# A change to a kernel

A Trainium2 kernel in raw Bass. Each change is traced through the code before it is run; then its result is given, and at the end why.

## The inputs

From the reference program:

~~~python
D_MODEL = 1024
BATCH = 1
SEQ = 256
DEPTH = 1
GRID_W = 64
WIN_H = 8
WIN_W = 16
NA_HEADS = 8
NA_HEAD_DIM = 64
NA_WIDTH = NA_HEADS * NA_HEAD_DIM
SG_GROUPS = 4
SG_GROUP_DIM = 128
SG_WIDTH = SG_GROUPS * SG_GROUP_DIM
SG_CHUNK = 128
IN_COLS = 3 * NA_WIDTH + 2 * SG_WIDTH + 2 * D_MODEL
PEER_HEADS = 8
PEER_N_KEYS = 128
PEER_N_EXPERTS = PEER_N_KEYS * PEER_N_KEYS
PEER_KEY_DIM = 256
PEER_HALF = PEER_KEY_DIM // 2
PEER_TOPK = 16
PEER_BLOCK = 128
DN_ALPHA = (2 * DEPTH) ** 0.25
DN_BETA = (8 * DEPTH) ** -0.25
LN_EPS = 1e-5
kernel_name = "hybrid_natten_sgu_peer_deepnorm"
_drawn_inputs = setup_inputs
def setup_inputs(seed: int = 0) -> dict:
    key = jax.random.key(seed)
    ks = jax.random.split(key, 20)
    f32 = jnp.float32
    nrm = lambda k, shp, sc: jax.random.normal(k, shp, f32) * sc
    L = DEPTH
    return {
        "x": nrm(ks[0], (BATCH, SEQ, D_MODEL), 1.0),
        "w_in": nrm(ks[1], (L, D_MODEL, IN_COLS), D_MODEL ** -0.5),
        "na_rpb": nrm(ks[2], (L, NA_HEADS, 2 * WIN_H - 1, 2 * WIN_W - 1), 0.1),
        "sg_norm_g": 1.0 + nrm(ks[3], (L, SG_WIDTH), 0.02),
        "sg_norm_b": nrm(ks[4], (L, SG_WIDTH), 0.02),
        "sg_spatial_w": nrm(ks[5], (L, SG_GROUPS, SG_CHUNK, SG_CHUNK), SG_CHUNK ** -0.5),
        "sg_spatial_b": 1.0 + nrm(ks[6], (L, SG_GROUPS, SG_CHUNK), 0.02),
        "w_branch_na": nrm(ks[7], (L, NA_WIDTH, D_MODEL), NA_WIDTH ** -0.5),
        "w_branch_sg": nrm(ks[8], (L, SG_WIDTH, D_MODEL), SG_WIDTH ** -0.5),
        "w_out": nrm(ks[9], (L, D_MODEL, D_MODEL), DN_BETA * D_MODEL ** -0.5),
        "ln1_g": 1.0 + nrm(ks[10], (L, D_MODEL), 0.02),
        "ln1_b": nrm(ks[11], (L, D_MODEL), 0.02),
        "peer_wq": nrm(ks[12], (L, D_MODEL, PEER_HEADS * PEER_KEY_DIM), D_MODEL ** -0.5),
        "peer_subkeys1": nrm(ks[13], (L, PEER_N_KEYS, PEER_HALF), PEER_HALF ** -0.5),
        "peer_subkeys2": nrm(ks[14], (L, PEER_N_KEYS, PEER_HALF), PEER_HALF ** -0.5),
        "peer_u": nrm(ks[15], (L, PEER_N_EXPERTS, D_MODEL), D_MODEL ** -0.5),
        "peer_v": nrm(ks[16], (L, PEER_N_EXPERTS, D_MODEL), DN_BETA),
        "ln2_g": 1.0 + nrm(ks[17], (L, D_MODEL), 0.02),
        "ln2_b": nrm(ks[18], (L, D_MODEL), 0.02),
    }
def setup_inputs(seed=0):
    import zlib
    import numpy as np
    out = dict(_drawn_inputs(seed))
    spreads = {}
    factors = {'na_rpb': 2.869,
     'sg_norm_g': 3.716,
     'sg_norm_b': 3.712,
     'sg_spatial_b': 3.512,
     'ln2_g': 2.87,
     'ln2_b': 2.903}
    for name, (base, spread) in spreads.items():
        noise = np.random.default_rng([zlib.crc32(name.encode()), seed]).standard_normal(out[name].shape)
        drawn = base * np.exp(spread * noise) if base else spread * noise
        out[name] = __import__('jax').numpy.asarray(drawn.astype(out[name].dtype))
    for name, factor in factors.items():
        out[name] = (out[name] * factor).astype(out[name].dtype)
    return out
~~~

## The kernel

This version passes the check below. Parts that the changes do not touch are left out, as marked.

~~~python
import math
import concourse.bass as bass
from concourse import mybir
F32 = mybir.dt.float32
F32R = mybir.dt.float32r
U32 = mybir.dt.uint32
ALU = mybir.AluOpType
ACT = mybir.ActivationFunctionType
AX_X = mybir.AxisListType.X
P = 128
D = 1024
T = 256
TB = T // P
KD = D // P
HEADS, DH = 8, 64
# ... lines 16 to 20 left out
KW = W5 // P
# ... lines 22 to 24 left out
TOPK = 16
# ... lines 26 to 33 left out
NPRE = 44
GROUP = 4
ROUNDS = (NB - NPRE) // GROUP
# ... lines 37 to 42 left out
FILLS = 24
FILL_BLOCK = NB - FILLS
ZEROS = 512
STARTING = 15
# ... lines 47 to 53 stand in the diff
JOBS = []
for _c, _n in enumerate(CHUNKS):
    if _n in ("na", "sg"):
        JOBS += [(_n + "0", [2 * _c]), (_n + "1", [2 * _c + 1])]
    else:
        JOBS.append((_n, [2 * _c, 2 * _c + 1]))
JOB = {n: j for j, (n, _) in enumerate(JOBS)}
JOB_OF_HC = {h: j for j, (_, hs) in enumerate(JOBS) for h in hs}
LAST_HC = {j: hs[-1] for j, (_, hs) in enumerate(JOBS)}
# ... lines 63 to 69 stand in the diff
PICKS_AT = {HC["w1"]: [0, 1], HC["w1"] + 1: [2], HC["w2"] + 1: [3, 4], HC["w3"]: [5]}
ROUTE_AT = {HC["w2"]: 0, HC["w3"] + 1: 1}
PICKED = 6
BATCHES = ((0, 1, 0, 1), (1, 2, 0, 1), (0, 2, 1, 2), (0, 2, 2, 4), (0, 2, 4, 6), (0, 2, 6, 8))
# ... lines 74 to 88 left out
def splits_by(cost):
    return int((NPRE - 2) * cost / ALL_COST + 1e-6)
EXP_AFTER = [min(NPRE, 3 + splits_by(batch_costs(n) + pick_costs(6 * BATCHES[n][3]) - pick_costs(6 * BATCHES[n - 1][3])))
# ... lines 92 to 96 left out
def hybrid_block(nc, x, w_in, na_rpb, sg_norm_g, sg_norm_b, sg_spatial_w, sg_spatial_b, w_branch_na,
# ... lines 98 to 103 left out
    ident = sb("ident", [P, P], 0)
    iota = sb("iota", [P, P], 512)
    act_hi = sb("act_hi", [P, KD, T], 1 * K1, F32R)
    act_lo = sb("act_lo", [P, KD, T], 9 * K1, F32R)
    xres = sb("xres", [P, TB, D], 17 * K1)
    w_raw = sb("w_raw", [P, 2, 2 * KW * W5], 25 * K1)
    w_hi = sb("w_hi", [P, 2, KW, W5], 57 * K1, F32R)
    w_lo = sb("w_lo", [P, 2, KW, W5], 73 * K1, F32R)
    qT = sb("qT", [P, KW, T], 89 * K1)
    kT = sb("kT", [P, KW, T], 93 * K1)
# ... lines 114 to 156 left out
    uT_hi = sb("uT_hi", [P, 4, KD, P], 169 * K1, F32R)
    uT_lo = sb("uT_lo", [P, 4, KD, P], 185 * K1, F32R)
# ... lines 159 to 184 left out
    ln1bT = small[:, 96:104]
    ps = nc.psum_tensor("ps", [P, 8, 512], F32).__enter__()
    weights = nc.dram_tensor("expert_weights", (NB * P, T), F32)
    table = weights.ap()
# ... lines 189 to 200 stand in the diff
             "ysgT_lo_done", "merged_sum", "mrg_hi_done", "mrg_lo_done", "ln_var", "ln_std", "shift_ready", "first_normed", "second_normed", "x1T_done", "scaled", "x1_ready", "ln1T_in",
             "act_hi_done", "act_lo_done", "pq_first", "pqT_first", "key_scores", "sc_copied", "soft_in", "soft_exp", "route_done",
             "zero_set", "zeroed", "scattered0", "scattered1", "g_in0", "g_in1", "g_in2", "g_in3",
             "g_fill_in0", "g_fill_in1", "g_fill_in2", "g_fill_in3", "fill_hid", "fill_done",
             "u_in0", "u_in1", "u_in2", "u_in3", "v_in0", "v_in1", "v_in2", "v_in3", "u_read", "u_turned", "uT_hi_done", "uT_lo_done", "v_hi_done",
             "v_lo_done", "a_done", "act_done", "hid_done", "hid_m", "hid_h", "y_first", "y_half", "y_done", "out_ready",
# ... lines 207 to 215 left out
        def wait(self, n=None):
# ... lines 217 to 219 left out
    def chunk_source(n):
        if n in COL0:
            return w_in[0, :, COL0[n]:COL0[n] + W5].rearrange("(p k) n -> p k n", p=P)
        if n in ("na", "sg"):
            w = w_branch_na if n == "na" else w_branch_sg
            return w[0].rearrange("(k p) n -> p k n", p=P)
        c = int(n[1]) * W5
        if n[0] == "w":
            return peer_wq[0, :, c:c + W5].rearrange("(p k) n -> p k n", p=P)
        return w_out[0, :, c:c + W5].rearrange("(k p) n -> p k n", p=P)
    def half_source(hc):
        c = hc // 2
        raw = w_raw[:, c % 2, :]
        if CHUNKS[c] in ("na", "sg"):
            return raw.rearrange("p (k n) -> p k n", k=KW)[:, :, (hc % 2) * W5:(hc % 2 + 1) * W5]
        return raw.rearrange("p (k n) -> p k n", k=KD)[:, (hc % 2) * KW:(hc % 2 + 1) * KW, :]
# ... lines 236 to 238 left out
    def _(sp):
# ... lines 240 to 246 left out
        for c, n in enumerate(CHUNKS):
            if c >= 2:
                sp.wait_ge(s["w_lo_done"], 2 * (c - 1))
            dst = w_raw[:, c % 2, :].rearrange("p (k n) -> p k n", k=KW if n in ("na", "sg") else KD)
            if c == 0:
                sp.dma_start(dst[:, 0:KW // 2, :], chunk_source(n)[:, 0:KW // 2, :]).then_inc(s["w_first"], 16)
# ... lines 253 to 262 stand in the diff
            if c == 2:
                sp.dma_start(bsT, sg_spatial_b[0].rearrange("g p -> p g"),
                             allow_slow_non_contiguous=True).then_inc(s["bs_in"], 16)
                sp.dma_start(sgn_g[:], sg_norm_g[0:1, :].broadcast_to([P, W5])).then_inc(s["sgn_in"], 16)
# ... lines 267 to 269 left out
            if c == 5:
                sp.dma_start(ln1g[:], ln1_g[0:1, :].broadcast_to([P, D])).then_inc(s["ln1_in"], 16)
                sp.dma_start(ln1b[:], ln1_b[0:1, :].broadcast_to([P, D])).then_inc(s["ln1_in"], 16)
                sp.dma_start(ln1gT, ln1_g[0].rearrange("(p k) -> p k", k=KD)).then_inc(s["ln1T_in"], 16)
                sp.dma_start(ln1bT, ln1_b[0].rearrange("(p k) -> p k", k=KD)).then_inc(s["ln1T_in"], 16)
        def load_u(b, slot):
            sp.dma_start(u_raw[:, slot, :], u_dram[bass.ds(b * P, P), :]).then_inc(s[f"u_in{slot}"], 16)
        def load_u_squares(b, slot):
            rows = u_dram[bass.ds(b * P, P), :].rearrange("(c i) (a m) -> a i c m", c=NQ, a=NQ)
            for a in range(NQ):
                sp.dma_start(u_raw[a * Q:(a + 1) * Q, slot, :].rearrange("p (c m) -> p c m", c=NQ), rows[a]) \
                    .then_inc(s[f"u_in{slot}"], 16)
        def load_v(b, slot):
            sp.dma_start(v_raw[:, slot, :], v_dram[bass.ds(b * P, P), :]).then_inc(s[f"v_in{slot}"], 16)
        def load_g_second(b, slot):
            sp.dma_start(g_in[:, slot, P:T], table[bass.ds(b * P, P), P:T]).then_inc(s[f"g_in{slot}"], 16)
# ... lines 286 to 289 left out
        def load_g(b, slot):
            sp.dma_start(g_in[:, slot, :], table[bass.ds(b * P, P), :]).then_inc(s[f"g_in{slot}"], 16)
        sp.wait_ge(s["mrg_lo_done"], 2)
        for n in range(2):
            load_u(block_of(n), n)
        for n in range(2, NPRE):
            sp.wait_ge(s["u_read"], n - 1)
            load_u(block_of(n), n % 2)
        sp.wait_ge(s["u_read"], NPRE - 1)
        load_u(block_of(NPRE), 0)
        sp.wait_ge(s["u_read"], NPRE)
        for k in range(1, GROUP):
            load_u_squares(block_of(NPRE + k), k)
        def next_round(j, r):
            b = CYCLE * GROUP * j + block_of(NPRE + GROUP * (r + 1))
            if r < 2:
                sp.wait_ge(s["u_read"], 2 * j + (NPRE + r + 1))
# ... lines 307 to 357 left out
        for n, (b, c, w) in enumerate(OUT_PARTS):
            sp.wait_ge(s["out_ready"], n + 1)
            sp.dma_start(out[0, b * P:(b + 1) * P, c:c + w], xres[:, b, c:c + w]).then_inc(s["stored"], 16)
        sp.wait_ge(s["stored"], 16 * len(OUT_PARTS))
    @block.gpsimd
    def _(pool):
        pool.memset(ident[:], 0.0).then_inc(s["pool_done"], 1)
# ... lines 365 to 385 left out
        pool.wait_ge(s["w_in1"], 16)
# ... lines 387 to 412 left out
        for t, h, k0, k1 in ORDER:
            for n, (t0, t1, h0, h1) in enumerate(BATCHES):
                if h == h0 and t == t0 and k0 == 0:
                    pool.wait_ge(s["route_done"], n + 1)
            if h and k0 == 0:
                pool.wait_ge(s[f"scattered{t}"], 16 * TOPK * h)
            for k in range(h * TOPK + k0, h * TOPK + k1):
                pool.indirect_dma_start(
                    out=table_cells, out_offset=bass.IndirectOffsetOnAxis(ap=cell[:, t, k:k + 1], axis=0),
                    in_=gw[:, t, k:k + 1], in_offset=None, compute_op=ALU.add) \
# ... lines 423 to 433 stand in the diff
            act.wait_ge(s["tp_done"], 6)
            act.activation(skT[:].rearrange("p a b -> p (a b)"), ps[:, 5, 0:2 * P], ACT.Copy) \
                .then_inc(s["tp_copied"], 1)
        def free_acc(ins, j):
            ins.then_inc(s[f"acc_free{j % 2}"], 1)
        def evacuate(j):
            name = JOBS[j][0]
            a = acc(j)
            act.wait_ge(s["w_used"], LAST_HC[j] + 1)
            if name in ("q", "k", "v"):
                dst = {"q": qT, "k": kT, "v": v_sb}[name]
                free_acc(act.activation(dst[:].rearrange("p a b -> p (a b)"), a, ACT.Copy), j)
            elif name[0] == "g":
                i = j - JOB["ga0"]
                dst = gates[:, 4 * i:4 * i + 4, :].rearrange("p a b -> p (a b)")
                free_acc(act.activation(dst, a, ACT.Tanh, scale=0.5), j)
            elif name in ("sv", "su"):
                dst = sv_sb if name == "sv" else su_sb
                free_acc(act.activation(dst[:].rearrange("p a b -> p (a b)"), a, ACT.Gelu_apprx_tanh), j)
            elif name in ("w0", "w1", "w2", "w3"):
# ... lines 454 to 457 left out
                free_acc(act.activation(pqT[:, i % 2, m0:KW].rearrange("p a b -> p (a b)"), a[:, m0 * T:KW * T],
                                        ACT.Copy), j)
        def attention_exp(h):
            act.wait_ge(s["max_done"], h + 1)
            for b in range(TB):
                act.activation(prob[:, h % 2, b, :], prob[:, h % 2, b, :], ACT.Exp,
                               bias=rmax[:, 2 * (h % 2) + b:2 * (h % 2) + b + 1],
                               accum_out=rsum[:, 2 * (h % 2) + b:2 * (h % 2) + b + 1]).then_inc(s["exp_done"], 1)
        def copy_probT(h):
# ... lines 467 to 469 left out
            act.activation(probT[:, h % 2].rearrange("p a b -> p (a b)"), ps[:, 5, :], ACT.Copy) \
                .then_inc(s["probT_copied"], 1)
        def yna_split(pair):
            act.wait_ge(s["pv_done"], 2 * pair + 2)
            act.activation(yna_hi[:, pair, :], ps[:, 6, 0:T], ACT.Copy).then_inc(s["yna_hi_done"], 1)
        def ysg_split(b):
            act.wait_ge(s["ysgT_done"], b + 1)
            act.activation(ysgT_hi[:, 2 * b:2 * b + 2, :].rearrange("p a b -> p (a b)"), ps[:, 7, :],
                           ACT.Copy).then_inc(s["ysgT_hi_done"], 1)
# ... lines 479 to 482 left out
        def first_query():
            act.wait_ge(s["pq_first"], 1)
            act.activation(pqT[:, 0, 0:2].rearrange("p a b -> p (a b)"), acc(JOB["w0"])[:, 0:2 * T], ACT.Copy) \
                .then_inc(s["pqT_first"], 1)
        def copy_scores(h0, h1):
            act.wait_ge(s["key_scores"], h1)
            act.activation(sc[:, h0:h1].rearrange("p a b c d -> p (a b c d)"),
                           ps[:, 4 + h0 % 2:5 + (h1 - 1) % 2, :].rearrange("p a b -> p (a b)"),
                           ACT.Copy).then_inc(s["sc_copied"], 1)
        def round_uT(read, banks, dst):
            act.wait_ge(s["u_read"], read + 1)
            act.activation(dst.rearrange("p a b -> p (a b)"), ps[:, banks:banks + 2, :].rearrange("p a b -> p (a b)"),
                           ACT.Copy).then_inc(s["uT_hi_done"], 1)
# ... lines 496 to 500 left out
        for hc in range(NHC + 2):
            if hc < NHC:
                c = hc // 2
                if hc == 0:
# ... lines 505 to 518 stand in the diff
            if ROUTE_AT.get(hc) == 0:
                route_exp(0)
            for j in range(len(JOBS)):
                if LAST_HC[j] == hc - 1 and not JOBS[j][0].startswith(("na", "sg", "o")):
                    evacuate(j)
# ... lines 524 to 531 stand in the diff
                yna_split((h - 4) // 2)
            if hc == HC["sv"] + 2:
                sqrt_var(0, TB)
            for b in range(2):
                if hc == YSGT0 + 2 * b + 1:
                    ysg_split(b)
            if hc in (HC["na"] + 2, HC["na"] + 3):
                i = hc - HC["na"] - 2
                act.wait_ge(s["merged_sum"], i + 1)
                act.activation(mrg_hi[:, 4 * i:4 * i + 4, :].rearrange("p a b -> p (a b)"),
                               gates[:, 4 * i:4 * i + 4, :].rearrange("p a b -> p (a b)"), ACT.Copy,
# ... lines 543 to 547 left out
            if hc == HC["w0"]:
                sqrt_var(1, TB)
                act.wait_ge(s["shift_ready"], 1)
                act.activation(xres[:, 1, :], xres[:, 1, :], ACT.Identity, bias=shift, scale=rstd[:, 1:2]) \
                    .then_inc(s["second_normed"], 1)
                act.wait_ge(s["ln1T_in"], 32)
                for k in range(KD):
                    act.wait_ge(s["tp_done"], 6 + k // 2 + 1)
                    act.activation(x1T[:, k, :], ps[:, 4 + k // 2, k % 2 * T:(k % 2 + 1) * T], ACT.Identity,
                                   bias=ln1bT[:, k:k + 1], scale=ln1gT[:, k:k + 1]).then_inc(s["x1T_done"], 1)
            if HC["w0"] + 3 <= hc and (hc - HC["w0"] - 3) % 2 == 0 and (hc - HC["w0"] - 3) // 2 < 4:
                i = (hc - HC["w0"] - 3) // 2
# ... lines 560 to 562 left out
        def gelu(n, bank, b):
            act.wait_ge(s["a_done"], n + 1)
            act.activation(H[:, bass.ds(b * T, T)], ps[:, bank, 0:T], ACT.Gelu_apprx_tanh) \
                .then_inc(s["act_done"], 1)
        def round_turned(turned, banks, slot):
            act.wait_ge(s["u_turned"], turned)
            act.activation(uT_hi[:, slot].rearrange("p a b -> p (a b)"),
                           ps[:, banks:banks + 2, :].rearrange("p a b -> p (a b)"),
                           ACT.Copy).then_inc(s["uT_hi_done"], 1)
        for n in range(NPRE):
            if n + 2 <= NPRE:
                round_uT(n + 2, 6 - 4 * (n % 2), uT_hi[:, (n + 2) % 4])
                for batch, after in enumerate(EXP_AFTER, EARLY):
                    if after == n + 2:
                        route_exp(batch)
            else:
                round_turned(1, turned_into(0, 1), 1)
            gelu(n, n % 2, block_of(n))
        def main_step(j, r, k, tail):
            turned = sum(TURNS) * j + TURNED[r]
            if k < 2:
                round_turned(turned + (k + 2), turned_into(r, k + 2), k + 2)
            elif not tail:
                if k == 3:
                    round_turned(sum(TURNS) * j + (sum(TURNS) + 1 if r == 2 else TURNED[r + 1] + 1),
                                 turned_into((r + 1) % CYCLE, 1), 1)
                elif r == 1:
                    round_turned(sum(TURNS) * j + TURNED[2], turned_into(r, 0), 0)
                else:
                    round_uT(2 * j + (NPRE + (r + 2) // 2), 6, uT_hi[:, 0])
            n = GROUP * r + NPRE + k
            gelu(CYCLE * GROUP * j + n, 4 + k % 2, CYCLE * GROUP * j + block_of(n))
        def round_v(m, k, landed):
            act.wait_ge(s[f"v_in{k}"], landed)
            for d in range(2):
                act.activation(v_hi[:, k, d * 512:(d + 1) * 512], v_raw[:, k, d * 512:(d + 1) * 512],
                               ACT.Copy).then_inc(s["v_hi_done"], 1)
# ... lines 600 to 612 left out
                round_v(BODY * i + k, k, 16 * i + (16 * (FILLS // GROUP) + 16))
        for t in range(TB):
            act.wait_ge(s["ln_var"], 2 * TB + t + 1)
            act.activation(rstd[:, t:t + 1], mv[:, 2 * t + 1:2 * t + 2], ACT.Sqrt, bias=eps).then_inc(s["ln_std"], 1)
# ... lines 617 to 628 stand in the diff
            ch.wait()
            for t in range(TB):
                dve.bn_aggr(mv[:, 2 * t:2 * t + 2], stats[:, 12 * t:12 * t + 6 * parts]).then_inc(s["ln_var"], 1)
        def normed(n, src, g, b, dst, done, gb_in, parts):
            dve.wait_ge(gb_in, 32)
            dve.wait_ge(s["ln_var"], TB * (n + 1))
            for t in range(TB):
                ch.step(dve.scalar_tensor_tensor(dst[:, t, :], src[:, t, :], mv[:, 2 * t:2 * t + 1], g[:],
                                                 ALU.subtract, ALU.mult))
# ... lines 638 to 641 left out
                for _, c, w in [p for p in parts if p[0] == t]:
                    dve.scalar_tensor_tensor(dst[:, t, c:c + w], dst[:, t, c:c + w], rstd[:, t:t + 1], b[:, c:c + w],
                                             ALU.mult, ALU.add).then_inc(done, 1)
        def logits(h):
# ... lines 646 to 649 left out
            dve.scalar_tensor_tensor(prob[:, h % 2], ps[:, 4, :].rearrange("p (b k) -> p b k", b=TB), DH ** -0.5,
# ... lines 651 to 665 left out
        def yna_split(pair):
            dve.wait_ge(s["yna_hi_done"], pair + 1)
            dve.tensor_tensor(yna_lo[:, pair, :], ps[:, 6, 0:T], yna_hi[:, pair, :].bitcast(F32),
                              ALU.subtract).then_inc(s["yna_lo_done"], 1)
        def gate_spatial(b):
            dve.wait_ge(s["bs_in"], 16)
            dve.wait_ge(s["acc_free%d" % (JOB["su"] % 2)], JOB["su"] // 2 + 1)
            dve.wait_ge(s["mix_done"], b + 1)
            for g in range(GROUPS):
                dve.scalar_tensor_tensor(ysg[:, b, g * P:(g + 1) * P], ps[:, 7, g * P:(g + 1) * P],
                                         bsT[:, g:g + 1], su_sb[:, b, g * P:(g + 1) * P],
                                         ALU.add, ALU.mult).then_inc(s["ysg_done"], 1)
        def ysg_split(b):
            dve.wait_ge(s["ysgT_hi_done"], b + 1)
            hi = ysgT_hi[:, 2 * b:2 * b + 2, :].rearrange("p a b -> p (a b)").bitcast(F32)
            dve.tensor_tensor(ysgT_lo[:, 2 * b:2 * b + 2, :].rearrange("p a b -> p (a b)"),
                              ps[:, 7, :], hi, ALU.subtract).then_inc(s["ysgT_lo_done"], 1)
        def merge(j):
            name = JOBS[j][0]
            dve.wait_ge(s["w_used"], LAST_HC[j] + 1)
# ... lines 686 to 688 left out
            if name[:2] == "sg":
                dve.wait_ge(s[f"acc_free{(JOB['gb1']) % 2}"], JOB["gb1"] // 2 + 1)
                dve.wait_ge(s[f"acc_free{(JOB['gb0']) % 2}"], JOB["gb0"] // 2 + 1)
                dve.scalar_tensor_tensor(gb, gb, 1.0, acc(j), ALU.add, ALU.mult) \
                    .then_inc(s[f"acc_free{j % 2}"], 1)
            else:
                dve.scalar_tensor_tensor(ga, ga, 1.0, acc(j), ALU.add, ALU.mult) \
                    .then_inc(s[f"acc_free{j % 2}"], 1)
                dve.wait_ge(s[f"acc_free{j % 2}"], j // 2 + 1)
                dve.tensor_tensor(ga, ga, gb, ALU.add).then_inc(s["merged_sum"], 1)
        def rest_merged(i):
            dve.wait_ge(s["mrg_hi_done"], i + 1)
            hi = mrg_hi[:, 4 * i:4 * i + 4, :].rearrange("p a b -> p (a b)").bitcast(F32)
            dve.scalar_tensor_tensor(mrg_lo[:, 4 * i:4 * i + 4, :].rearrange("p a b -> p (a b)"),
                                     gates[:, 4 * i:4 * i + 4, :].rearrange("p a b -> p (a b)"), 0.5, hi,
                                     ALU.mult, ALU.subtract).then_inc(s["mrg_lo_done"], 1)
        def residual(i):
            j = JOB["o0"] + i
            for t in range(TB):
                if i == 1 and t == 0:
                    dve.wait_ge(s["o1_first"], 1)
                else:
                    dve.wait_ge(s["w_used"], LAST_HC[j] + 1)
                cols = xres[:, t, i * W5:(i + 1) * W5]
                ins = dve.scalar_tensor_tensor(cols, cols, ALPHA, acc(j)[:, t * W5:(t + 1) * W5], ALU.mult, ALU.add)
                if t == 0:
                    ins.then_inc(s["residual"], 1)
                    dve.wait_ge(s["residual"], i + 1)
                else:
                    ins.then_inc(s[f"acc_free{j % 2}"], 1)
                    dve.wait_ge(s[f"acc_free{j % 2}"], j // 2 + 1)
                row_stats(xres, t, i)
        def complete_rows(t):
            if t == 0:
                dve.wait_ge(s["ln1_in"], 32)
                dve.wait_ge(s["second_normed"], 1)
                dve.wait_ge(s["tp_done"], 10)
            dve.tensor_tensor(xres[:, t, :], xres[:, t, :], ln1g[:], ALU.mult).then_inc(s["scaled"], 1)
            dve.wait_ge(s["scaled"], t + 1)
            dve.tensor_tensor(xres[:, t, :], xres[:, t, :], ln1b[:], ALU.add).then_inc(s["x1_ready"], 1)
# ... lines 729 to 737 left out
        def pick(n):
# ... lines 739 to 742 left out
            else:
                ch.wait()
                c = cand[:, t, :]
                first, second = topv[:, t, h, 0, :], topv[:, t, h, 1, :]
# ... lines 747 to 762 left out
        def route(batch, spent):
# ... lines 764 to 766 left out
            ks = slice(hs.start * TOPK, hs.stop * TOPK)
# ... lines 768 to 771 left out
            dve.tensor_tensor(g4, cv[:, ts, hs, :], best, ALU.subtract).then_inc(s["soft_in"], 1)
# ... lines 773 to 784 left out
            rows, columns = (chalff[:, f, ts, hs, :].rearrange("p t h k -> p t (h k)") for f in range(2))
# ... lines 786 to 788 left out
            ch.step(dve.tensor_tensor(columns, columns, beyond, ALU.add))
            ch.step(dve.tensor_scalar(rows, rows, 1.0, 0.0, ALU.subtract, ALU.max))
            ch.wait()
            for t in range(t0, t1):
                for f, dst in enumerate((e1f, e2f)):
# ... lines 794 to 805 left out
                    ch.step(dve.tensor_reduce(dst[:, t, ks], same, AX_X, ALU.add))
                    spent = pre_split(spent, step)
            ch.wait()
            ch.step(dve.scalar_tensor_tensor(ids[:, ts, ks], e1f[:, ts, ks], float(NK), e2f[:, ts, ks], ALU.mult, ALU.add))
            ch.wait()
            for t in range(t0, t1):
                ch.step(dve.tensor_scalar(cell[:, t, ks], ids[:, t, ks], float(T), column[:, t:t + 1],
# ... lines 813 to 824 left out
        for hc in range(NHC + 2):
            if hc < NHC:
                if hc == 0:
# ... lines 828 to 835 stand in the diff
            if hc in (HC["na"] + 2, HC["na"] + 3):
                rest_merged(hc - HC["na"] - 2)
            for j in range(len(JOBS)):
                if LAST_HC[j] == hc - 1:
                    if JOBS[j][0].startswith(("na", "sg")):
                        merge(j)
                    elif JOBS[j][0].startswith("o"):
                        residual(j - JOB["o0"])
            h = hc - ATT0 - 1
            if 0 <= h < HEADS:
                logits(h)
            if 0 <= h - 1 < HEADS:
                normalise(h - 1)
            if h - 4 >= 1 and (h - 4) % 2 == 1 and h - 4 < HEADS:
                yna_split((h - 4) // 2)
            if hc == HC["sv"] + 2:
                dve.wait_ge(s["acc_free%d" % (JOB["sv"] % 2)], JOB["sv"] // 2 + 1)
# ... lines 853 to 855 left out
            if hc == HC["sv"] + 3:
# ... lines 857 to 862 left out
            if hc == HC["w0"]:
# ... lines 864 to 869 left out
                dve.tensor_scalar(xres[:, 0, :], xres[:, 0, :], mv[:, 0:1], rstd[:, 0:1], ALU.subtract,
                                  ALU.mult).then_inc(s["first_normed"], 1)
                for g in range(4):
                    hi = act_hi[:, 2 * g:2 * g + 2, :]
                    dve.wait_ge(s["x1T_done"], 2 * g + 2)
                    dve.tensor_copy(hi, x1T[:, 2 * g:2 * g + 2, :]).then_inc(s["act_hi_done"], 1)
                    dve.wait_ge(s["act_hi_done"], 4 + g + 1)
                    dve.tensor_tensor(act_lo[:, 2 * g:2 * g + 2, :], x1T[:, 2 * g:2 * g + 2, :], hi.bitcast(F32),
                                      ALU.subtract).then_inc(s["act_lo_done"], 1)
# ... lines 879 to 881 left out
            if HC["w0"] < hc <= HC["w0"] + TB:
                complete_rows(hc - HC["w0"] - 1)
# ... lines 884 to 892 left out
                spent = pre_split(spent, PICK_COST[n % 3])
            spent = route(batch, spent)
        def turn(n, r, slot, landed):
# ... lines 896 to 905 stand in the diff
                for k in range(1, GROUP):
                    before = 8 * NPRE if k == 1 else 0
                    turn(n + k, r, k, 16 * NQ * CYCLE * j + (before + 16 * NQ * (r + 1)))
# ... lines 909 to 912 left out
                if r == 1:
                    turn(n + GROUP, 2, 0, (2 + NQ) * 16 * j + (8 * NPRE + (2 + NQ) * 16))
# ... lines 915 to 921 left out
        dve.wait_ge(s["act_done"], NB)
# ... lines 923 to 925 left out
        def rest_v(m, slot):
            for d in range(2):
                dve.wait_ge(s["v_hi_done"], 2 * m + d + 1)
                dve.tensor_tensor(v_lo[:, slot, d * 512:(d + 1) * 512], v_raw[:, slot, d * 512:(d + 1) * 512],
                                  v_hi[:, slot, d * 512:(d + 1) * 512].bitcast(F32),
                                  ALU.subtract).then_inc(s["v_lo_done"], 1)
        def hidden(m, b, place, landed, head, second):
            c = P if second else 0
            slot = place
# ... lines 935 to 940 left out
            dve.tensor_copy(hid_hi[:, slot, c:T], cells).then_inc(s["hid_h"], 1)
            dve.wait_ge(s["hid_h"], m + 1)
            dve.tensor_tensor(hid_lo[:, slot, c:T], cells, hid_hi[:, slot, c:T].bitcast(F32),
                              ALU.subtract).then_inc(s["hid_done"], 1)
# ... lines 945 to 950 left out
        dve.wait_ge(s["act_done"], NPRE // 2 + BODY)
# ... lines 952 to 955 left out
        dve.wait_ge(s["act_done"], NB)
# ... lines 957 to 961 left out
        def second_residual(t, c, w):
# ... lines 963 to 966 left out
            for q in range(c // 512, (c + w) // 512):
                row_stats(xres, t, q)
# ... lines 969 to 971 left out
        def centre(t):
            dve.wait_ge(s["ln_var"], 2 * TB + t + 1)
            ch.step(dve.scalar_tensor_tensor(xres[:, t, :], xres[:, t, :], mv[:, 2 * t:2 * t + 1], ln2g[:],
                                             ALU.subtract, ALU.mult))
        def scale(t):
# ... lines 977 to 979 left out
            for _, c, w in [p for p in OUT_PARTS if p[0] == t]:
                dve.scalar_tensor_tensor(xres[:, t, c:c + w], xres[:, t, c:c + w], rstd[:, t:t + 1], ln2b[:, c:c + w],
# ... lines 982 to 997 left out
    def _(pe):
        pe.wait_ge(s["ident_ready"], 3)
        def columns(ap, k):
            return ap.rearrange("p (c k) -> p c k", k=KD)[:, :, k]
        def transpose_rows(ready, wait_free):
            for t, g in ((t, g) for t in range(TB) for g in range(4)):
                if g == 0:
                    if t == 0:
                        wait_free()
                    pe.wait_ge(*ready[t])
                for k in range(2):
                    ins = pe.transpose(ps[:, 4 + g, k * T + t * P:k * T + (t + 1) * P],
                                       columns(xres[:, t, :], 2 * g + k), ident[:])
                if t == TB - 1:
                    ins.then_inc(s["tp_done"], 1)
        def keep_busy(turns):
# ... lines 1014 to 1022 stand in the diff
            ins.then_inc(s["tp_done"], 1)
            pe.wait_ge(s["sk_in"], 32)
            for f in range(2):
                ins = pe.transpose(ps[:, 5, f * P:(f + 1) * P], sk_raw[:, f, :], ident[:])
# ... lines 1027 to 1032 stand in the diff
                pe.wait_ge(s["logit_done"], h)
            p0 = DH * (h % 2)
            for b in range(TB):
                ins = pe.matmul(ps[:, 4, b * T:(b + 1) * T], qT[p0:p0 + DH, h // 2, b * P:(b + 1) * P],
                                kT[p0:p0 + DH, h // 2, :], start=True, stop=True)
            ins.then_inc(s["score_done"], 1)
        def transpose_probs(h):
# ... lines 1040 to 1042 left out
            for kb in range(TB):
                for b in range(TB):
                    ins = pe.transpose(ps[:, 5, kb * T + b * P:kb * T + (b + 1) * P],
                                       prob[:, h % 2, b, kb * P:(kb + 1) * P], ident[:])
            ins.then_inc(s["probT_done"], 1)
        def times_v(h):
            pe.wait_ge(s["probT_copied"], h + 1)
            pe.wait_ge(s["acc_free0"], 2)
# ... lines 1051 to 1053 left out
            for kb in range(TB):
                ins = pe.matmul(ps[p0:p0 + DH, 6, 0:T], v_sb[:, kb, h * DH:(h + 1) * DH], probT[:, h % 2, kb, :],
                                start=(kb == 0), stop=(kb == TB - 1))
            ins.then_inc(s["pv_done"], 1)
        def mix(b):
# ... lines 1059 to 1061 left out
            for g in range(GROUPS):
                ins = pe.matmul(ps[:, 7, g * P:(g + 1) * P], wsT[:, g, :], sv_sb[:, b, g * P:(g + 1) * P],
                                start=True, stop=True)
            ins.then_inc(s["mix_done"], 1)
        def transpose_ysg(b2):
# ... lines 1067 to 1069 left out
            for k in range(2):
                for t in range(TB):
                    g = 2 * b2 + k
                    ins = pe.transpose(ps[:, 7, k * T + t * P:k * T + (t + 1) * P],
                                       ysg[:, t, g * P:(g + 1) * P], ident[:])
            ins.then_inc(s["ysgT_done"], 1)
        def key_scores(h):
            i = h // 2
            j = JOB["w0"] + i
            if h == 0:
                pe.wait_ge(s["pqT_first"], 1)
                pe.wait_ge(s["act_lo_done"], 8)
            elif h % 2 == 0 or h == 1:
                pe.wait_ge(s[f"acc_free{j % 2}"], j // 2 + 1)
                if h > 1:
                    pe.wait_ge(s["sc_copied"], i + 1)
            for t in range(TB):
                for f in range(2):
                    c = (t * 2 + f) * NK
                    ins = pe.matmul(ps[:, 4 + h % 2, c:c + NK], pqT[:, i % 2, 2 * (h % 2) + f, t * P:(t + 1) * P],
                                    skT[:, f, :], start=True, stop=True)
            ins.then_inc(s["key_scores"], 1)
        def transpose_u(landed, slot, banks):
            pe.wait_ge(s[f"u_in{slot}"], landed)
            for k in range(KD):
                ins = pe.transpose(ps[:, banks + k // 4, (k % 4) * P:(k % 4 + 1) * P],
                                   columns(u_raw[:, slot, :], k), ident[:])
            ins.then_inc(s["u_read"], 1)
        for hc in range(NHC + 2):
            if hc == NHC - 1:
                pe.wait_ge(s["act_lo_done"], 8)
                transpose_u(16, 0, 6)
                pe.wait_ge(s[f"acc_free{JOB['w2'] % 2}"], JOB["w2"] // 2 + 1)
                transpose_u(16, 1, 2)
            if hc < NHC:
                j = JOB_OF_HC[hc]
                name, hcs = JOBS[j]
                first = hc == hcs[0]
                if first and j >= 2:
                    pe.wait_ge(s[f"acc_free{j % 2}"], j // 2)
                if name in ("na0", "sg0"):
                    n = {"na0": ("yna_lo_done", HEADS // 2), "sg0": ("ysgT_lo_done", 2)}[name]
                    pe.wait_ge(s[n[0]], n[1])
                if name == "o0" and first:
# ... lines 1114 to 1124 stand in the diff
                if name in ("sg0", "sg1"):
                    a_hi, a_lo = ysgT_hi, ysgT_lo
                k0 = KW * hcs.index(hc)
                natural = name in ("v", "sv", "su", "o0", "o1")
# ... lines 1129 to 1139 stand in the diff
                        for part in range(3):
                            ah = (a_hi, a_lo, a_hi)[part]
                            wh = (w_hi, w_hi, w_lo)[part]
                            if natural:
                                dst = a[:, m * W5:(m + 1) * W5]
                                l = ah[:, k0 + k, m * P:(m + 1) * P]
                                r = wh[:, slot, k, :]
                                opens = first and k == 0 and part == 0
                            else:
                                dst = a[:, m * T:(m + 1) * T]
                                l = wh[:, slot, k, m * P:(m + 1) * P]
                                r = ah[:, k0 + k, :]
                                opens = first and k == 0 and part == 0 and m % 2 == 0
                            ins = pe.matmul(dst, l, r, start=opens, stop=(hc == hcs[-1] and k == KW - 1 and part == 2),
                                            skip_group_check=True)
                    if name == "o1" and hc == hcs[-1] and m == 0:
                        ins.then_inc(s["o1_first"], 1)
                    if name == "w0" and hc == hcs[-1] and m == 1:
                        ins.then_inc(s["pq_first"], 1)
                    if name == "w0" and hc == hcs[-1] and m == 2:
                        key_scores(0)
                    if name == "w1" and first and m == 1:
                        key_scores(1)
                ins.then_inc(s["w_used"], 1)
            if hc == 1:
                transpose_constants()
            h = hc - ATT0
            if 0 <= h < HEADS:
                scores(h)
            if 0 <= h - 2 < HEADS:
                transpose_probs(h - 2)
            if 0 <= h - 4 < HEADS:
# ... lines 1172 to 1177 left out
            if hc == HC["o1"] + 1:
                def free_banks():
                    pe.wait_ge(s["ysgT_lo_done"], 2)
                    pe.wait_ge(s["yna_lo_done"], HEADS // 2)
                    pe.wait_ge(s["probT_copied"], HEADS)
                    keep_busy(NORMING)
                transpose_rows([(s["first_normed"], 1), (s["second_normed"], 1)], free_banks)
            if hc >= HC["w0"] + 4 and (hc - HC["w0"]) % 2 == 0:
                for h in range(hc - HC["w0"] - 2, hc - HC["w0"]):
                    key_scores(h)
        def expert_inputs(slot, bank):
            for k in range(KD):
                for part in range(3):
                    ins = pe.matmul(ps[:, bank, 0:T], (uT_hi, uT_hi, uT_lo)[part][:, slot, k, :],
                                    (act_hi, act_lo, act_hi)[part][:, k, :],
                                    start=(k == 0 and part == 0), stop=(k == KD - 1 and part == 2))
            ins.then_inc(s["a_done"], 1)
        def pre_four(i, head, last):
            for k in range(4):
                n = 4 * i + k
                pe.wait_ge(s["uT_lo_done"], n + 1)
                if not (last and k == 3):
                    transpose_u(32 * i + 16 * ((k + 2) // 2 + 1), k % 2, 6 - 4 * (k % 2))
                if not (head and k < 2):
                    pe.wait_ge(s["act_done"], n - 1)
                expert_inputs(k, k % 2)
        pre_four(0, True, False)
        with pe.Fori(1, NPRE // 4 - 1) as i:
            pre_four(i, False, False)
        pre_four(NPRE // 4 - 1, False, True)
        def main_four(j, r, last):
            for k in range(GROUP):
                n = CYCLE * GROUP * j + (NPRE + GROUP * r + k)
                pe.wait_ge(s["uT_lo_done"], n + 1)
                pe.wait_ge(s["act_done"], n - 1)
                expert_inputs(k, 4 + k % 2)
                if k == 1 and r != 1 and not last:
                    landed = 2 * 16 if r == 0 else (2 + NQ) * 16 + 16
                    transpose_u((2 + NQ) * 16 * j + (8 * NPRE + landed), 0, 6)
# ... lines 1217 to 1221 left out
        def fill(i, opens=False):
            for k in range(GROUP):
                pe.wait_ge(s["fill_hid"], GROUP * i + (k + 1))
                pe.wait_ge(s[f"v_in{k}"], 16 * i + 16)
                for d in range(2):
                    ins = pe.matmul(ps[:, d, :], g_fill[:, k, :], v_raw[:, k, d * 512:(d + 1) * 512],
# ... lines 1228 to 1232 left out
        def expert_outputs(m, k, t, opens=False, closes=False, halves=(0, 1)):
            for part in range(3):
                h = (hid_hi, hid_lo, hid_hi)[part][:, k, t * P:(t + 1) * P]
                v = (v_hi, v_hi, v_lo)[part]
                for d in halves:
                    ins = pe.matmul(ps[:, 2 * t + d, :], h, v[:, k, d * 512:(d + 1) * 512],
# ... lines 1239 to 1294 left out
~~~

## The check

Each version is built for the chip and then run in the instruction-level simulator with its race detector on. The run must end, and the outputs must be finite and agree with the reference within bounds. A version can fail by a data race, a semaphore race, a deadlock, NaN or inf, wrong values, a read of memory that it has not written, or a refusal by the build. The simulator fills memory that was never written with NaN and refuses most reads of bytes that still belong to an earlier tile.

## Change 1, to the kernel above

~~~diff
--- before.py
+++ after.py
@@ -47,7 +47,7 @@
 NORMING = 30
 ZERO_DMAS = 16
 ZERO_AT = {c: 2 if c in (7, 9, 11, 13) else 1 for c in range(4, 16)}
-CHUNKS = ["q", "k", "v", "sv", "su", "ga0", "ga1", "gb0", "gb1", "sg", "na", "o0", "o1", "w0", "w1", "w2", "w3"]
+CHUNKS = ["v", "q", "k", "sv", "su", "ga0", "ga1", "gb0", "gb1", "sg", "na", "o0", "o1", "w0", "w1", "w2", "w3"]
 COL0 = {"q": 0, "k": W5, "v": 2 * W5, "su": 3 * W5, "sv": 4 * W5,
         "ga0": 5 * W5, "ga1": 6 * W5, "gb0": 7 * W5, "gb1": 8 * W5}
 NHC = 2 * len(CHUNKS)
@@ -63,7 +63,7 @@
 HC = {n: 2 * c for c, n in enumerate(CHUNKS)}
 BIAS_HEADS = ((0, 2), (2, 5), (5, HEADS))
 BIAS_RUN = (ROWS - 1) * RPB_W + GRID_W
-ATT0 = HC["v"] + 2
+ATT0 = HC["k"] + 2
 MIX0 = HC["sv"] + 5
 YSGT0 = MIX0 + 3
 OUT_PARTS = [(0, 0, D), (1, 0, D // 2), (1, D // 2, D // 2)]
@@ -189,12 +189,16 @@
     table_cells = table.rearrange("e t -> (e t)").unsqueeze(1)
     def block_of(n):
         return NB - NPRE // 2 + n if n < NPRE // 2 else n - NPRE // 2
+    def turned_inputs(half, t):
+        return ps[:, 4 + 2 * t + half, :].rearrange("p (k q) -> p k q", q=P)
+    def inputs_of(dst, half, t):
+        return dst[:, 4 * half:4 * half + 4, t * P:(t + 1) * P]
     def turned_into(r, slot):
         return 6 if slot == 0 else (2, 0)[(r + slot + 1) % 2]
     def acc(j):
         return ps[:, 2 * (j % 2):2 * (j % 2) + 2, :].rearrange("p a b -> p (a b)")
     names = ["x_in0", "x_in1", "rpb_in0", "rpb_in1", "rpb_in2", "ws_in", "bs_in", "sgn_in", "ln1_in", "sk_in", "ln2_in",
-             "w_first", "w_second", "w_hi_first", "w_lo_first", "w_in0", "w_in1", "w_hi_done", "w_lo_done", "w_used", "o1_first", "residual", "acc_free0", "acc_free1",
+             "w_first", "w_second", "w_third", "c1_first", "w_hi_first", "w_lo_first", "w_hi_third", "w_lo_third", "w_in0", "w_in1", "w_hi_done", "w_lo_done", "w_used", "o1_first", "residual", "acc_free0", "acc_free1",
              "pool_done", "mask_done", "ident_ready", "tp_done", "tp_copied", "score_done", "logit_done",
              "max_done", "exp_done", "prob_ready", "probT_done", "probT_copied", "pv_done", "yna_hi_done",
              "yna_lo_done", "mix_done", "sgln_done", "ysg_done", "ysgT_done", "ysgT_hi_done",
@@ -253,10 +257,15 @@
                 for t in range(TB):
                     sp.dma_start(xres[:, t, :], x[0, t * P:(t + 1) * P, :]).then_inc(s[f"x_in{t}"], 16)
                 sp.dma_start(dst[:, KW // 2:KW, :], chunk_source(n)[:, KW // 2:KW, :]).then_inc(s["w_second"], 16)
-                sp.dma_start(dst[:, KW:KD, :], chunk_source(n)[:, KW:KD, :]).then_inc(s["w_in0"], 16)
+                k6 = KW + KW // 2
+                sp.dma_start(dst[:, KW:k6, :], chunk_source(n)[:, KW:k6, :]).then_inc(s["w_third"], 16)
+                sp.dma_start(dst[:, k6:KD, :], chunk_source(n)[:, k6:KD, :]).then_inc(s["w_in0"], 16)
+            elif c == 1:
+                sp.dma_start(dst[:, 0:KW, :], chunk_source(n)[:, 0:KW, :]).then_inc(s["c1_first"], 16)
+                sp.dma_start(dst[:, KW:KD, :], chunk_source(n)[:, KW:KD, :]).then_inc(s["w_in1"], 16)
             else:
                 sp.dma_start(dst, chunk_source(n)).then_inc(s[f"w_in{c % 2}"], 16)
-            if c == 0:
+            if c == 1:
                 sp.dma_start(ws_raw[:], sg_spatial_w[0].rearrange("g p q -> p g q")).then_inc(s["ws_in"], 16)
                 sp.dma_start(sk_raw[:, 0, :], peer_subkeys1[0]).then_inc(s["sk_in"], 16)
                 sp.dma_start(sk_raw[:, 1, :], peer_subkeys2[0]).then_inc(s["sk_in"], 16)
@@ -423,11 +432,10 @@
                     .then_inc(s[f"scattered{t}"], 16)
     @block.scalar
     def _(act):
-        def split_act(n, first_tp):
-            for g in range(4):
-                act.wait_ge(s["tp_done"], first_tp + g + 1)
-                act.activation(act_hi[:, 2 * g:2 * g + 2, :].rearrange("p a b -> p (a b)"), ps[:, 4 + g, :],
-                               ACT.Copy).then_inc(s["act_hi_done"], 1)
+        def round_inputs(half):
+            for t in range(TB):
+                act.wait_ge(s["tp_done"], 2 * t + half + 1)
+                act.activation(inputs_of(act_hi, half, t), turned_inputs(half, t), ACT.Copy).then_inc(s["act_hi_done"], 1)
         def copy_constants():
             act.wait_ge(s["tp_done"], 5)
             act.activation(wsT[:].rearrange("p a b -> p (a b)"), ps[:, 4, :], ACT.Copy).then_inc(s["tp_copied"], 1)
@@ -505,14 +513,24 @@
                     act.wait_ge(s["w_first"], 16)
                     act.activation(w_hi[:, 0, 0:KW // 2], half_source(0)[:, 0:KW // 2], ACT.Copy) \
                         .then_inc(s["w_hi_first"], 1)
-                    split_act(0, 0)
+                    round_inputs(0)
                     act.wait_ge(s["w_second"], 16)
+                elif hc == 1:
+                    round_inputs(1)
+                    act.wait_ge(s["w_third"], 16)
+                    act.activation(w_hi[:, 1, 0:KW // 2], half_source(1)[:, 0:KW // 2], ACT.Copy) \
+                        .then_inc(s["w_hi_third"], 1)
+                    act.wait_ge(s["w_in0"], 16)
+                elif hc == 2:
+                    act.wait_ge(s["c1_first"], 16)
                 else:
                     act.wait_ge(s[f"w_in{c % 2}"], 16 * (c // 2 + 1))
                 if hc >= 2:
                     act.wait_ge(s["w_used"], hc - 1)
-                k0 = 0 if hc else KW // 2
+                k0 = KW // 2 if hc < 2 else 0
                 act.activation(w_hi[:, hc % 2, k0:KW], half_source(hc)[:, k0:KW], ACT.Copy).then_inc(s["w_hi_done"], 1)
+            if 0 <= hc - ATT0 - 2 < HEADS:
+                attention_exp(hc - ATT0 - 2)
             if hc == HC["w1"]:
                 first_query()
                 copy_scores(0, 1)
@@ -524,8 +542,6 @@
             if hc == 3:
                 copy_constants()
             h = hc - ATT0 - 1
-            if 0 <= h < HEADS:
-                attention_exp(h)
             if 0 <= h - 2 < HEADS:
                 copy_probT(h - 2)
             if h - 4 >= 1 and (h - 4) % 2 == 1 and h - 4 < HEADS:
@@ -617,12 +633,11 @@
     @block.vector
     def _(dve):
         ch = Chain(dve, s["dve"])
-        def split_act(first_tp, first_hi):
-            for g in range(4):
-                dve.wait_ge(s["act_hi_done"], first_hi + g + 1)
-                dst = act_lo[:, 2 * g:2 * g + 2, :].rearrange("p a b -> p (a b)")
-                hi = act_hi[:, 2 * g:2 * g + 2, :].rearrange("p a b -> p (a b)").bitcast(F32)
-                dve.tensor_tensor(dst, ps[:, 4 + g, :], hi, ALU.subtract).then_inc(s["act_lo_done"], 1)
+        def rest_of_inputs(half):
+            for t in range(TB):
+                dve.wait_ge(s["act_hi_done"], 2 * half + t + 1)
+                dve.tensor_tensor(inputs_of(act_lo, half, t), turned_inputs(half, t),
+                                  inputs_of(act_hi, half, t).bitcast(F32), ALU.subtract).then_inc(s["act_lo_done"], 1)
         def row_stats(src, t, q):
             ch.step(dve.bn_stats(stats[:, 12 * t + 6 * q:12 * t + 6 * q + 6], src[:, t, 512 * q:512 * q + 512]))
         def means_and_variances(parts):
@@ -828,8 +843,13 @@
                     dve.wait_ge(s["w_hi_first"], 1)
                     dve.tensor_tensor(w_lo[:, 0, 0:KW // 2], half_source(0)[:, 0:KW // 2],
                                       w_hi[:, 0, 0:KW // 2].bitcast(F32), ALU.subtract).then_inc(s["w_lo_first"], 1)
-                    split_act(0, 0)
-                k0 = 0 if hc else KW // 2
+                    rest_of_inputs(0)
+                if hc == 1:
+                    rest_of_inputs(1)
+                    dve.wait_ge(s["w_hi_third"], 1)
+                    dve.tensor_tensor(w_lo[:, 1, 0:KW // 2], half_source(1)[:, 0:KW // 2],
+                                      w_hi[:, 1, 0:KW // 2].bitcast(F32), ALU.subtract).then_inc(s["w_lo_third"], 1)
+                k0 = KW // 2 if hc < 2 else 0
                 dve.wait_ge(s["w_hi_done"], hc + 1)
                 dve.tensor_tensor(w_lo[:, hc % 2, k0:KW], half_source(hc)[:, k0:KW], w_hi[:, hc % 2, k0:KW].bitcast(F32),
                                   ALU.subtract).then_inc(s["w_lo_done"], 1)
@@ -896,10 +916,9 @@
             banks = turned_into(r, slot)
             dve.wait_ge(s[f"u_in{slot}"], landed)
             dve.wait_ge(s["uT_lo_done"], n - (1 if slot == 3 or (r, slot) == (0, 1) else 3 if slot == 0 else 2))
-            if (r, slot) == (0, 2):
-                dve.wait_ge(s["act_done"], n - 2)
             dve.transpose(free(ps[:, banks, :], (Q, NQ), (P, KD), (1, Q)),
                           u_raw[:, slot, :].rearrange("p (c j k) -> p c k j", c=NQ, k=KD)).then_inc(s["u_turned"], 1)
+        dve.wait_ge(s[f"acc_free{JOB['w3'] % 2}"], JOB["w3"] // 2 + 1)
         with dve.Fori(0, CYCLES) as j:
             for r in range(CYCLE):
                 n = CYCLE * GROUP * j + (NPRE + GROUP * r)
@@ -1014,9 +1033,14 @@
             for _ in range(turns):
                 pe.transpose(ps[:, 7, 3 * P:4 * P], ident[:], ident[:])
         keep_busy(STARTING)
-        transpose_rows([(s[f"x_in{t}"], 16) for t in range(TB)], lambda: None)
+        for t in range(TB):
+            pe.wait_ge(s[f"x_in{t}"], 16)
+            for half in range(2):
+                for k in range(4):
+                    ins = pe.transpose(turned_inputs(half, t)[:, k], columns(xres[:, t, :], 4 * half + k), ident[:])
+                ins.then_inc(s["tp_done"], 1)
         def transpose_constants():
-            pe.wait_ge(s["act_lo_done"], 2)
+            pe.wait_ge(s["act_lo_done"], 4)
             pe.wait_ge(s["ws_in"], 16)
             for g in range(GROUPS):
                 ins = pe.transpose(ps[:, 4, g * P:(g + 1) * P], ws_raw[:, g, :], ident[:])
@@ -1027,6 +1051,7 @@
             ins.then_inc(s["tp_done"], 1)
         def scores(h):
             pe.wait_ge(s["acc_free1"], 1)
+            pe.wait_ge(s["acc_free0"], 2)
             if h == 0:
                 pe.wait_ge(s["tp_copied"], 2)
             else:
@@ -1114,11 +1139,9 @@
                     pe.wait_ge(s["mrg_lo_done"], 1)
                 if name == "o0" and not first:
                     pe.wait_ge(s["mrg_lo_done"], 2)
-                if name == "q":
-                    pe.wait_ge(s["act_lo_done"], 1 if first else 4)
                 if name == "w0" and not first:
                     pe.wait_ge(s["act_lo_done"], 8)
-                if hc:
+                if hc >= 2:
                     pe.wait_ge(s["w_lo_done"], hc + 1)
                 a_hi, a_lo = {"n": (yna_hi, yna_lo), "s": (act_hi, act_lo), "o": (mrg_hi, mrg_lo)} \
                     .get(name[0], (act_hi, act_lo))
@@ -1129,11 +1152,15 @@
                 a = acc(j)
                 slot = hc % 2
                 columns_of = range(TB if natural else 4)
-                for m, ks in [(m, range(KW)) for m in columns_of] if hc not in (0, HC["w0"]) else \
+                for m, ks in [(m, range(KW)) for m in columns_of] if hc not in (0, 1, HC["w0"]) else \
                         [(m, range(k, k + KW // 2)) for k in (0, KW // 2) for m in columns_of]:
-                    if hc == 0 and m == 0:
-                        pe.wait_ge(s["w_lo_first" if ks.start == 0 else "w_lo_done"], 1)
-                        pe.wait_ge(s["act_lo_done"], 1 + ks.start // 2)
+                    if hc < 2 and m == 0:
+                        if ks.start:
+                            pe.wait_ge(s["w_lo_done"], hc + 1)
+                        else:
+                            pe.wait_ge(s["w_lo_third" if hc else "w_lo_first"], 1)
+                    if hc < 2 and ks.start == 0:
+                        pe.wait_ge(s["act_lo_done"], 2 * hc + m + 1)
                     if hc == HC["w0"] and m == 0:
                         pe.wait_ge(s["act_lo_done"], 5 + ks.start // 2)
                     for k in ks:
~~~

### Trace

1. The diff, hunk by hunk.
- `CHUNKS` begins `v, q, k`; `ATT0 = HC["k"] + 2`, which is 6 as before.
- `turned_inputs` views bank `4 + 2 * t + half` as 4 x 128; `inputs_of` takes four k-rows and one token half of act_hi/act_lo.
- New semaphores: w_third, c1_first, w_hi_third, w_lo_third.
- SP: chunk 0 arrives in four pieces, chunk 1 in two; ws and sk loads follow chunk 1.
- ACT: `split_act` becomes `round_inputs(half)`; hc 0, 1 and 2 get new waits; `attention_exp` moves one hc later and ahead of the evacuations.
- DVE: `rest_of_inputs(half)` and a half-split `w_lo` at hc 1.
- DVE `turn`: the `act_done` wait at (0, 2) goes; a wait on w3's acc_free comes before the loop.
- PE: x transposed by t then half; constants wait for act_lo_done 4; `scores` also waits for acc_free0 2; hc 0 and 1 wait per m.

2. Job numbers: v 0, q 1, k 2, sv 3, su 4, ga0 to gb1 5 to 8, sg 9 and 10, na 11 and 12, o 13 and 14, w0 to w3 15 to 18. Only the first three change. v and k use banks 0-1, q uses banks 2-3. `scores` needs q (acc_free1 1) and k (acc_free0 2, v being 1). Both waits are present. `times_v` needs v, and its acc_free0 2 is more than enough.

3. Input transposes. PE order is t0/half0 (bank 4, tp_done 1), t0/half1 (bank 5, 2), t1/half0 (bank 6, 3), t1/half1 (bank 7, 4). ACT waits `2 * t + half + 1`: 1 and 3 for half 0, 2 and 4 for half 1. DVE waits `2 * half + t + 1` on act_hi_done: 1, 2, 3, 4. Each bank has one PE writer, then ACT, then DVE, each behind a completion increment. The DVE subtraction has one PSUM input. Shapes are [P, 4, 128] on every operand. `keep_busy` writes bank 7 earlier on the same PE queue, where matmuls complete in order. `transpose_constants` rewrites banks 4 and 5 after act_lo_done 4, so every reader has ended.

4. First matmuls. v is natural, so m is the token block. hc 0, ks 0-1: w_lo_first 1, act_lo_done 1 then 2. ks 2-3: w_lo_done 1. hc 1 reads k rows 4-7, which are half 1: w_lo_third 1, act_lo_done 3 then 4, later w_lo_done 2. `opens` falls on hc 0, k 0 for each m, and each m fills its own bank. The loose `if hc >= 2` wait is replaced for hc 1 by these lines.

5. Weight pieces. `half_source(1)[:, 0:2]` is raw rows 4-5, loaded under w_third; rows 6-7 come under w_in0 16. hc 2 needs rows 0-3 of chunk 1: c1_first. hc 3 waits w_in1 16, the only 16 so far on it. Chunk 2 then brings w_in0 to 32, matching `16 * (c // 2 + 1)`. Each counter has one outstanding transfer per value here. Refilling raw slot 0 waits w_lo_done 2, behind both DVE halves, and these follow ACT's reads through w_hi_first, w_hi_third and w_hi_done.

6. ws and sk after chunk 1: SP has no wait for c < 2, so ws_in and sk_in cannot hang on PE. Counts remain tp_done 6, act_hi_done 4 and act_lo_done 4 before the second use, as `4 + g + 1` and `5 + ks.start // 2` expect.

7. Can the moved `attention_exp` deadlock? Head 0 runs at ACT hc 8 and needs max_done 1 from DVE hc 7, which needs scores(0) at PE hc 6, which needs k evacuated at ACT hc 6. DVE at hc 8 reaches normalise(0) after w_lo(8) and logits(1); the latter needs scores(1) at PE hc 7. transpose_probs(0) at PE hc 8 follows. Head 7 falls on hc 15, and copy_probT(7) on hc 16. A middle head, 3, has exp at hc 11 and its transpose at PE hc 11. ACT's w_hi(11) needs only w_used 10. No cycle appears. prob and rmax are doubled on h % 2, and logits(h + 2) follows normalise(h) on DVE.

8. The removed wait in `turn`. `turned_into(0, 2)` is `(2, 0)[1]` = 0, and a turn covers NQ x KD x Q = 1024 fp32 columns: banks 0 and 1. In the pre phase `expert_inputs(k, k % 2)` writes banks 0 and 1, and `gelu(n, n % 2, ...)` reads them; item 43 uses bank 1. With j = 0, turn (0, 2) has n = 46, and the removed line demanded act_done 44: all pre gelus ended. Does another line still order it?

9. Candidate `uT_lo_done >= n - 2` = 44. That is DVE's own count, and it is the very value PE awaits before `expert_inputs(43)` (`n + 1`). It lets item 43 start; it does not show that it ended.

10. Candidate u_in2. SP loads slot 2 after u_read 44, the transposing of item 43, which PE issues before `expert_inputs(41)`. It gives no order with item 43.

11. Candidate ACT's progress. At n = 43 ACT runs `round_turned(1, ...)`, which needs turn 45, and only then `gelu(43, 1)`. So even an observed uT_hi_done from item 45 precedes gelu(43). Turn 46 follows turn 45 on DVE and is free to start first.

12. Candidate the new wait: w3 is job 18, so acc_free0 >= 10. That orders w3's evacuation of banks 0-1, long before item 43. It says nothing of pre-phase accumulators. Lines 909 to 912 are left out; the printed lines show no substitute for act_done 44 there.

13. Later cycles: main items use banks 4 and 5, so the removed wait matters only at j = 0. There DVE writes banks 0-1 while PE may be writing bank 1 and ACT may be reading it. The Trainium skill's PSUM page says that two engines on one bank and quadrant at once collide, and that the hardware does not arbitrate.

14. Weighing: the new load, split and attention order closes everywhere. The unordered pair is DVE's transpose for (0, 2) against `expert_inputs(43)` and `gelu(43)` in bank 1. The race detector should report it; wrong values would only be a consequence. The forecast is a data race, with the left-out lines as the remaining doubt.

Verdict before the run: it fails with a data race (chance of passing: 17 in 100).

### Result

The version failed with a data race.

~~~text
PsumBankConflict: PSUM bank conflict (core 0): DVE WRITE(ps) and the earlier PE WRITE(ps) both use PSUM bank 0, partitions 0-31, and nothing orders them: the earlier instruction is PE instruction #2979 and engine DVE is only synchronized with PE instructions through #2955.
Prior Instruction I-6545 :  PE Matmult out=[dt.float32@ps_set:[[4096, 128], [1, 256]]] in=[dt.float32r@act_hi_51_set+1792:[[2048, 128], [1, 256]], dt.float32r@uT_lo_103_set+2944:[[4096, 128], [1, 128]]] start_tensor_calc=False stop_tensor_calc=True tile_size=(128, 128) tile_position=(0, 0)  update:S[a_done]++1
Current Instruction I-3857 : DVE StreamTranspose wait:S[uT_lo_done]>=R[DVE_tmp_3845] out=[dt.float32@ps_set:[[4096, 128], [32, 4], [128, 8], [1, 32]]] in=[dt.float32@u_raw_101_set+2048:[[4096, 128], [256, 4], [1, 8], [8, 32]]]  update:S[u_turned]++1
~~~

## Trying a fix

Steps 8 to 14 found this: DVE `turn` (0, 2), reading slot 2 of `u_raw`, has lost `act_done`. The message's PE #2979, slot 2 of `uT_lo`, is item 42 in bank 0; step 14 named item 43 in bank 1. One wait for `act_done` 44 must order both.

~~~diff
--- before.py
+++ after.py
@@ -917,4 +917,6 @@
             dve.wait_ge(s[f"u_in{slot}"], landed)
             dve.wait_ge(s["uT_lo_done"], n - (1 if slot == 3 or (r, slot) == (0, 1) else 3 if slot == 0 else 2))
+            if (r, slot) == (0, 2):
+                dve.wait_ge(s["act_done"], n - 2)
             dve.transpose(free(ps[:, banks, :], (Q, NQ), (P, KD), (1, Q)),
                           u_raw[:, slot, :].rearrange("p (c j k) -> p c k j", c=NQ, k=KD)).then_inc(s["u_turned"], 1)
~~~

At j = 0, n is 46, so `act_done` 44 puts both PE's writes and ACT's reads of banks 0 and 1 before the turn. `gelu(43, 1)` needs only the first turn, which DVE issues earlier, so no cycle arises; before the loop the same wait would deadlock. The passing kernel had this count. The remaining risk is a later fault that this conflict hid, which seems small because the main phase is otherwise unchanged. Chance of passing: 92 in 100.

The patched version passed the check.

The pass bears out the restored wait as a cure at j = 0; the patched version was not run on a chip. It gives up one part of the change: running that turn beside items 42 and 43. In later cycles it adds order that banks 0 and 1 do not need; a fixed count of `NPRE` there, untested, would avoid it. "needs only the first turn" omits `a_done` 44.

## Why change 1 failed

The PSUM page of the Trainium skill gives the deciding rule: accesses by two engines to one bank and quadrant must be ordered, whatever the addresses. Before the change, `act_done` gave that order, because each gelu ends after the matmuls it reads. The page reports collisions as errors with damaged data, so a run on the chip could end with that error and wrong values when the accesses overlap (not run).

The trace in hindsight. Steps 8 to 12 decided it.

Step 14 is false in "The unordered pair is DVE's transpose for (0, 2) against `expert_inputs(43)`": item 42 in bank 0 was unordered too, and it was the one reported. Item 43 in bank 1 was exposed by the printed waits as well.

Step 7's "needs only w_used 10" is false: w_hi(11) also waits for w_in1 48 (c = 5). No deadlock follows.

Step 12 left lines 909 to 912 open; the failing run showed that nothing there ordered the pair.

To carry over. When a wait on a consumer's counter is dropped before a PSUM bank is reused, check that the remaining waits together prove that the last matmuls and reads of that bank ended; a count of operand preparation only shows that they could start.
